# Matmul issue order in the RWKV chunk scores and chunk scan, and the PSUM layout of the scan's output sums

A Trainium2 kernel in Tile, reviewed for correctness before it was run.

## The reference

~~~python
import jax, jax.numpy as jnp
from jax import lax
import numpy as np
D_MODEL = 1024
BATCH = 1
SEQ = 512
DEPTH = 2
N_META = 16
D_CONV = D_MODEL
CONV_WIDTH = 31
D_RWKV = D_MODEL
HEAD_SIZE = 64
N_RWKV_HEADS = D_RWKV // HEAD_SIZE
RANK_W = 64
RANK_A = 64
RANK_G = 128
D_FF = 2816
LN_EPS = 1e-5
GN_EPS = 64e-5
ALPHA = (2 * DEPTH) ** 0.25
BETA = (8 * DEPTH) ** -0.25
RWKV_COLS = 3 * D_RWKV + RANK_W + RANK_A + RANK_G
N_IN = 2 * D_CONV + RWKV_COLS + 2 * D_MODEL
kernel_name = "hybrid_conformer_rwkv7_macaron_deepnorm"
def _layer_norm(x, g, b, eps=LN_EPS):
    xf = x.astype(jnp.float32)
    mu = jnp.mean(xf, axis=-1, keepdims=True)
    var = jnp.mean(jnp.square(xf - mu), axis=-1, keepdims=True)
    y = (xf - mu) * lax.rsqrt(var + eps)
    return (y * g.astype(jnp.float32) + b.astype(jnp.float32)).astype(x.dtype)
def _swiglu(x, wg, wu, wd):
    return (jax.nn.silu(x @ wg) * (x @ wu)) @ wd
def _shift(z):
    return jnp.pad(z, ((0, 0), (1, 0), (0, 0)))[:, :-1]
def _conv_branch(glu_a, glu_b, conv_w, conv_b, ln_g, ln_b, wo):
    u = glu_a * jax.nn.sigmoid(glu_b)
    kern = conv_w[:, None, :].astype(u.dtype)
    u = lax.conv_general_dilated(u, kern, window_strides=(1,),
                                 padding=[(CONV_WIDTH - 1, 0)],
                                 dimension_numbers=("NWC", "WIO", "NWC"),
                                 feature_group_count=D_CONV) + conv_b
    u = jax.nn.silu(_layer_norm(u, ln_g, ln_b))
    return u @ wo
def _rwkv7_scan(r, decay, k, v, kk, a):
    B, L, H, N = r.shape
    xs = tuple(jnp.moveaxis(t, 1, 0) for t in (r, decay, k, v, kk, a))
    def step(S, inp):
        r_t, w_t, k_t, v_t, kk_t, a_t = inp
        sa = jnp.einsum("bhvk,bhk->bhv", S, -kk_t)
        S = (S * w_t[:, :, None, :]
             + sa[..., None] * (kk_t * a_t)[:, :, None, :]
             + v_t[..., None] * k_t[:, :, None, :])
        y = jnp.einsum("bhvk,bhk->bhv", S, r_t)
        return S, y
    S0 = jnp.zeros((B, H, N, N), jnp.float32)
    _, ys = lax.scan(step, S0, xs)
    return jnp.moveaxis(ys, 0, 1)
def _rwkv_branch(zr, time_mix, w0, w_up, a0, a_up, g_up, k_k, k_a, r_k, lnx_g, lnx_b, wo):
    B, L, _ = zr.shape
    H, N = N_RWKV_HEADS, HEAD_SIZE
    zr = zr + (_shift(zr) - zr) * time_mix
    r, k, v, zw, za, zg = jnp.split(
        zr, np.cumsum([D_RWKV, D_RWKV, D_RWKV, RANK_W, RANK_A]).tolist(), axis=-1)
    w = -jax.nn.softplus(-(w0 + jnp.tanh(zw) @ w_up)) - 0.5
    decay = jnp.exp(-jnp.exp(w.astype(jnp.float32)))
    a = jax.nn.sigmoid(a0 + za @ a_up)
    g = jax.nn.sigmoid(zg) @ g_up
    kk = (k * k_k).reshape(B, L, H, N).astype(jnp.float32)
    kk = kk / jnp.maximum(jnp.linalg.norm(kk, axis=-1, keepdims=True), 1e-12)
    k = k * (1.0 + (a - 1.0) * k_a)
    hd = lambda t: t.reshape(B, L, H, N).astype(jnp.float32)
    rh, kh, vh, ah = hd(r), hd(k), hd(v), hd(a)
    y = _rwkv7_scan(rh, decay.reshape(B, L, H, N), kh, vh, kk, ah)
    mu = jnp.mean(y, axis=-1, keepdims=True)
    var = jnp.mean(jnp.square(y - mu), axis=-1, keepdims=True)
    y = ((y - mu) * lax.rsqrt(var + GN_EPS)).reshape(B, L, D_RWKV)
    y = y * lnx_g.astype(jnp.float32) + lnx_b.astype(jnp.float32)
    bonus = jnp.sum(rh * kh * r_k.astype(jnp.float32), axis=-1, keepdims=True) * vh
    y = (y + bonus.reshape(B, L, D_RWKV)).astype(zr.dtype) * g
    return y @ wo
def _mixer(x, w_in, time_mix, conv_w, conv_b, conv_ln_g, conv_ln_b, conv_wo,
           w0, w_up, a0, a_up, g_up, k_k, k_a, r_k, lnx_g, lnx_b, rwkv_wo, w_out):
    z = x @ w_in
    glu_a, glu_b, zr, gate_c, gate_r = jnp.split(
        z, np.cumsum([D_CONV, D_CONV, RWKV_COLS, D_MODEL]).tolist(), axis=-1)
    yc = _conv_branch(glu_a, glu_b, conv_w, conv_b, conv_ln_g, conv_ln_b, conv_wo)
    yr = _rwkv_branch(zr, time_mix, w0, w_up, a0, a_up, g_up, k_k, k_a, r_k,
                      lnx_g, lnx_b, rwkv_wo)
    h = jax.nn.sigmoid(gate_c) * yc + jax.nn.sigmoid(gate_r) * yr
    return h @ w_out
def setup_inputs(seed: int = 0) -> dict:
    key = jax.random.key(seed)
    ks = iter(jax.random.split(key, 40))
    nrm = lambda shape, s: jax.random.normal(next(ks), shape, jnp.float32) * s
    gain = lambda shape: 1.0 + nrm(shape, 0.02)
    D, F, Ld = D_MODEL, D_FF, DEPTH
    return {
        "x": nrm((BATCH, SEQ, D), 1.0),
        "meta_tokens": nrm((N_META, D), 1.0),
        "ln1_g": gain((Ld, D)), "ln1_b": nrm((Ld, D), 0.02),
        "ffn1_wg": nrm((Ld, D, F), D ** -0.5),
        "ffn1_wu": nrm((Ld, D, F), D ** -0.5),
        "ffn1_wd": nrm((Ld, F, D), F ** -0.5 * BETA),
        "w_in": nrm((Ld, D, N_IN), D ** -0.5),
        "time_mix": jax.random.uniform(next(ks), (Ld, RWKV_COLS), jnp.float32),
        "conv_w": nrm((Ld, CONV_WIDTH, D_CONV), CONV_WIDTH ** -0.5),
        "conv_b": nrm((Ld, D_CONV), 0.02),
        "conv_ln_g": gain((Ld, D_CONV)), "conv_ln_b": nrm((Ld, D_CONV), 0.02),
        "conv_wo": nrm((Ld, D_CONV, D), D_CONV ** -0.5),
        "w0": jax.random.uniform(next(ks), (Ld, D_RWKV), jnp.float32, -6.0, 1.0),
        "w_up": nrm((Ld, RANK_W, D_RWKV), 0.5 * RANK_W ** -0.5),
        "a0": nrm((Ld, D_RWKV), 0.1),
        "a_up": nrm((Ld, RANK_A, D_RWKV), RANK_A ** -0.5),
        "g_up": nrm((Ld, RANK_G, D_RWKV), RANK_G ** -0.5),
        "k_k": 0.85 + nrm((Ld, D_RWKV), 0.02),
        "k_a": gain((Ld, D_RWKV)),
        "r_k": nrm((Ld, N_RWKV_HEADS, HEAD_SIZE), 0.1),
        "lnx_g": gain((Ld, D_RWKV)), "lnx_b": nrm((Ld, D_RWKV), 0.02),
        "rwkv_wo": nrm((Ld, D_RWKV, D), D_RWKV ** -0.5),
        "w_out": nrm((Ld, D, D), D ** -0.5 * BETA),
        "ln2_g": gain((Ld, D)), "ln2_b": nrm((Ld, D), 0.02),
        "ffn2_wg": nrm((Ld, D, F), D ** -0.5),
        "ffn2_wu": nrm((Ld, D, F), D ** -0.5),
        "ffn2_wd": nrm((Ld, F, D), F ** -0.5 * BETA),
        "ln3_g": gain((Ld, D)), "ln3_b": nrm((Ld, D), 0.02),
    }
def reference(x, meta_tokens, ln1_g, ln1_b, ffn1_wg, ffn1_wu, ffn1_wd, w_in, time_mix,
              conv_w, conv_b, conv_ln_g, conv_ln_b, conv_wo, w0, w_up, a0, a_up, g_up,
              k_k, k_a, r_k, lnx_g, lnx_b, rwkv_wo, w_out, ln2_g, ln2_b,
              ffn2_wg, ffn2_wu, ffn2_wd, ln3_g, ln3_b):
    B = x.shape[0]
    meta = jnp.broadcast_to(meta_tokens.astype(x.dtype)[None], (B, N_META, D_MODEL))
    h = jnp.concatenate([meta, x], axis=1)
    for l in range(DEPTH):
        h = _layer_norm(ALPHA * h + 0.5 * _swiglu(h, ffn1_wg[l], ffn1_wu[l], ffn1_wd[l]),
                        ln1_g[l], ln1_b[l])
        m = _mixer(h, w_in[l], time_mix[l], conv_w[l], conv_b[l], conv_ln_g[l],
                   conv_ln_b[l], conv_wo[l], w0[l], w_up[l], a0[l], a_up[l], g_up[l],
                   k_k[l], k_a[l], r_k[l], lnx_g[l], lnx_b[l], rwkv_wo[l], w_out[l])
        h = _layer_norm(ALPHA * h + m, ln2_g[l], ln2_b[l])
        h = _layer_norm(ALPHA * h + 0.5 * _swiglu(h, ffn2_wg[l], ffn2_wu[l], ffn2_wd[l]),
                        ln3_g[l], ln3_b[l])
    return h[:, N_META:]
_drawn_inputs = setup_inputs
def setup_inputs(seed=0):
    import zlib
    import numpy as np
    out = dict(_drawn_inputs(seed))
    spreads = {}
    factors = {'conv_b': 8.0,
     'conv_ln_g': 8.0,
     'conv_ln_b': 8.0,
     'w_up': 8.0,
     'a0': 8.0,
     'k_k': 8.0,
     'k_a': 8.0,
     'lnx_g': 8.0,
     'lnx_b': 8.0}
    for name, (base, spread) in spreads.items():
        noise = np.random.default_rng([zlib.crc32(name.encode()), seed]).standard_normal(out[name].shape)
        drawn = base * np.exp(spread * noise) if base else spread * noise
        out[name] = __import__('jax').numpy.asarray(drawn.astype(out[name].dtype))
    for name, factor in factors.items():
        out[name] = (out[name] * factor).astype(out[name].dtype)
    return out
~~~

## The kernel before

This version passed the check below.

Parts that the change does not touch are left out, as marked.

~~~python
from contextlib import ExitStack
import concourse.bass as bass
import concourse.tile as tile
from concourse import mybir
from concourse.masks import make_identity
F32 = mybir.dt.float32
F32R = mybir.dt.float32r
I32 = mybir.dt.int32
AF = mybir.ActivationFunctionType
ALU = mybir.AluOpType
AX = mybir.AxisListType
PSUM = bass.MemoryType.PSUM
DRAM = bass.MemoryType.DRAM
P = 128
D = 1024
KT = D // P
SEQ = 512
NM = 16
T = NM + SEQ
DEPTH = 2
F = 2816
FT = F // P
FH = FT // 2
TAPS = 31
HS = 64
C = 64
NCH = SEQ // C
LN_EPS = 1e-5
GN_EPS = 64e-5
ALPHA = (2 * DEPTH) ** 0.25
DECAY = 0.6065306597126334
REUSE = "tile"
WB = (2, 2)
XW = (2, 2)
XF = 4
TAIL = 3
JTAIL = 4
HEAD = 2
LOTS = (2, 2, 2, 1)
LOW = [(j, o) for o in range(8) for j in (0, 2)] + [(1, o) for o in range(8)]
NORMB = "ch"
GNACT = ()
YR = (0, 3, 6)
CV = (0, 4, 7, 8)
YRLATE = 1
BEHIND = None
CLATE = 16
W0 = 2
CV0 = 2
GQ = 1
JSQ = 2
DMACOLS = ()
G3 = 3
G3L = 0
POST_LATE = 0
SC_LATE = 50
CUTA = 1
CUTD = 1
CUTS = 2
CVL = 1
YQ = (3,)
JHEAD = 2
BONB = 1
SQ = 1
AEARLY = 0
AHEAD = (1, 2)
B4 = 4
TMP = 2
FILL = ((0, 0, 0, 0, 0, 0), 2, (0, 0, 0, 0, 0, 2), (5, 5, 7, 7), ((0, 0, 0, 0, 0, 1), (0, 0, 0, 0, 0, 0)))
CONV_LATE = 4000
CONV_CUT = 1
POST = 1
NEWTON = 1
LB = 4
START = (2, 0)
META = (1, 7)
VECS = ["ln1_g", "ln1_b", "conv_b", "conv_ln_g", "conv_ln_b", "w0", "a0", "k_k", "k_a",
        "r_k", "lnx_g", "lnx_b", "ln2_g", "ln2_b", "ln3_g", "ln3_b"]
class Trunk:
    def __init__(self, ctx, tc, ins, out):
        self.ctx, self.tc, self.nc, self.d, self.out = ctx, tc, tc.nc, ins, out
    def nosync(self, later, earlier):
        self.tc.add_manual_dep(
# ... lines 84 to 89 left out
    def wunit(self, *srcs, dst=None, dma=False):
        srcs = [s if isinstance(s, tuple) else (slice(0, P), s) for s in srcs]
        kt = srcs[0][1].shape[1]
        raw = self.wp.tile([P, KT, P], F32, name="w_raw", bufs=WB[0])
        if dst is None:
            pool, bufs = self.wring[self.wi % len(self.wring)]
            self.wi += 1
            dst = [pool.tile([P, KT, P], F32R, name=x, bufs=bufs) for x in ("w_hi", "w_lo")]
# ... lines 98 to 149 left out
    def enter(self, name, **kw):
        pool = self.tc.tile_pool(name=name, bufs=1, reuse_waits=REUSE, **kw)
        return pool, pool.__enter__()
    @staticmethod
    def leave(pool):
        pool.__exit__(None, None, None)
    def mac1(self, pm, w, x, s, nk, xk=0, first=True, last=True):
        hi, lo = w
        xh, xl = x
# ... lines 159 to 164 left out
    def halves(self, x, t0, n):
        return x[:, t0:t0 + 2 * n].rearrange("p (h n) -> p h n", h=2)
    def mac(self, pm, w, x, t0, n, nk, wk=0, xk=0, first=True, last=True):
        hi, lo = w
        xh, xl = x
# ... lines 170 to 178 left out
    def setup(self):
        nc, tc, ctx = self.nc, self.tc, self.ctx
        cp = self.cp = ctx.enter_context(tc.tile_pool(name="const", bufs=1))
        self.lp = ctx.enter_context(tc.tile_pool(name="layer", bufs=2))
        self.wp = ctx.enter_context(tc.tile_pool(name="weights", bufs=3))
        self.w0 = (self.wp, WB[1])
        self.dp = ctx.enter_context(tc.tile_pool(name="scratch", bufs=1, space=DRAM))
        self.ident = cp.tile([P, P], F32, name="ident")
        make_identity(nc, self.ident)
        self.ones = cp.tile([P, P], F32, name="ones")
        nc.vector.memset(self.ones, 1.0 / D)
        self.bones = cp.tile([P, P], F32, name="bones")
# ... lines 191 to 193 left out
        self.msk = cp.tile([P, 2, C], F32, name="msk")
        nc.vector.memset(self.msk, 1.0)
        self.msk0 = cp.tile([NM, 2, NM], F32, name="msk0")
# ... lines 197 to 205 left out
        self.mskb = cp.tile([C, 3 * NM], F32, name="mskb")
# ... lines 207 to 211 left out
        self.smask = cp.tile([P, T], F32, name="smask")
# ... lines 213 to 215 left out
        self.eps = cp.tile([P, 1], F32, name="eps")
        nc.vector.memset(self.eps, LN_EPS)
        self.e1 = [cp.tile([P, T + 1], F32, name=f"e1_{i}") for i in range(2)]
# ... lines 219 to 221 left out
        self.xh = cp.tile([P, KT, T], F32R, name="xh")
        self.xl = cp.tile([P, KT, T], F32R, name="xl")
# ... lines 224 to 252 left out
    def layer_vectors(self, l, room, mm):
# ... lines 254 to 264 left out
        vec = lp.tile([P, P], F32, name="vec")
# ... lines 266 to 269 left out
        tm = lp.tile([P, 26], F32, name="tm")
        nc.scalar.copy(tm, ps[:, P:P + 26])
        omtm = lp.tile([P, 26], F32, name="omtm")
# ... lines 273 to 277 left out
        cw = lp.tile([P, KT, TAPS], F32, name="cw")
        nc.scalar.mul(cw.rearrange("p o t -> p (o t)"), ps[:, :KT * TAPS], 0.5)
        v8 = lambda x: vec[:, VECS.index(x) * KT:(VECS.index(x) + 1) * KT]
        nkk = lp.tile([P, KT], F32, name="nkk")
        nc.vector.tensor_scalar_mul(nkk, v8("k_k"), -1.0)
        omka = lp.tile([P, KT], F32, name="omka")
        nc.vector.tensor_scalar(omka, v8("k_a"), -0.5, 1.0,
                                op0=ALU.mult, op1=ALU.add)
        half = lp.tile([P, 2, KT], F32, name="half")
# ... lines 287 to 294 left out
    def rsqrt(self, x, np_, n):
        nc = self.nc
        y, t = (self.mp.tile([P, 16], F32, name=f"rs{i}", bufs=2)[0:np_, 0:n] for i in range(2))
# ... lines 298 to 311 left out
    def layer_norm(self, h, y, ssum, t0, n, gname, bname, pool, st, dst, vec, silu=False):
# ... lines 313 to 318 left out
        for g in range(2):
# ... lines 320 to 322 left out
            sq = pool.tile([P, 4, 264], F32, name="ln_sq", bufs=2)
            nc.scalar.activation(sq[:, :, :n], yh[:, ks], AF.Square)
            sqs.append(sq)
        rstd = pool.tile([P, 264], F32, name="ln_rstd", bufs=2)
# ... lines 327 to 364 left out
    def ffn(self, l, which, t0, n, gname, bname, pre, final=False, head=None, extra=()):
# ... lines 366 to 371 left out
        def mm(name="mm", bufs=6):
            return pp.tile([P, 512], F32, name=name, bufs=bufs)
        def st():
            return mm("st", 2)
        def up(fc, f):
# ... lines 377 to 382 left out
            def evac(h, ps):
                g = fp.tile([P, 264], F32, name="g", bufs=3)[:, :n]
# ... lines 385 to 414 left out
        def room():
            nonlocal fpool, fp, y, ssum, hh, hl
            fpool, fp = self.enter(f"ffn{l}{which}")
            y = fp.tile([P, KT, T], F32, name="y")
            ssum = fp.tile([P, T], F32, name="ssum")
            hh, hl = (fp.tile([P, FH, T], F32R, name=x) for x in ("hh", "hl"))
            return y, ssum, lambda: fp.tile([P, 4, 264], F32, name="ln_sq", bufs=2).rearrange(
# ... lines 422 to 475 left out
    def fetch_ahead(self, l, which):
# ... lines 477 to 479 left out
        elif l + 1 < DEPTH or which == 0:
            l, which = (l, 2) if which == 0 else (l + 1, 1)
            for j in range(AHEAD[which - 1]):
                self.ahead.append(tuple(
                    self.wunit(self.d[f"ffn{which}_{x}"][l].rearrange("(k p) c -> p k c", p=P)
                               [:, :, j * P:(j + 1) * P]) for x in ("wg", "wu")))
    def store(self, y, t0, n, pool, mm):
        nc = self.nc
        for i in range(SEQ // P):
            a = t0 + i * P
            ot = pool.tile([P, D], F32, name="ot", bufs=2)
            for g in range(2):
                ps = mm()
                for o in range(4):
                    nc.tensor.transpose(ps[:, o * P:(o + 1) * P], y[:, 4 * g + o, a:a + P],
                                        self.ident)
                (nc.vector.tensor_copy, nc.scalar.copy)[g](ot[:, g * 512:(g + 1) * 512], ps)
            nc.sync.dma_start(out=self.out[0, i * P:(i + 1) * P, :], in_=ot)
    def mixer(self, l, last, pre, more):
# ... lines 499 to 501 left out
        dram = lambda name, shape: self.dp.tile(shape, F32, name=f"{name}{l}")
        self.ys = dram("yscr", [D, T])
        self.cs = dram("cscr", [D, T])
        self.bs = dram("bscr", [D, T])
        self.gs = dram("gscr", [2 * D, T])
# ... lines 507 to 515 left out
        first = [[pm[:, h, :T // 2] for h in range(2)] for pm in pms]
        first.append([pm[:, :T // 2] for pm in self.glu0])
        self.loaded = {0: self.ahead.pop()}
        pre = pre(lambda: self.sm("tr"))
        next(pre)
        for h in range(2):
            self.together([self.mac1(pm[h], w, self.x, slice(h * (T // 2), (h + 1) * (T // 2)), KT)
                           for w, pm in zip(self.ahead, first)])
            next(pre)
        self.ahead = []
# ... lines 526 to 529 left out
        for i in range(2):
            u = self.cvp.tile([P, TAPS - 1 + T], F32, name=f"cu{i}")
            nc.vector.memset(u[:, 0:TAPS - 1], 0.0)
            self.cu.append(u)
        fill = []
        for ct in range(KT):
# ... lines 536 to 541 left out
        def prep(q, fills):
            Q = {}
            for n, _ in zip(fills, self.prep(q, Q)):
                filler(n)
            return Q
        Q = prep(0, FILL[0])
# ... lines 548 to 553 left out
        N = prep(1, FILL[2])
        post = iter(())
        self.cuts = CUTS
        for q in range(4):
# ... lines 558 to 581 left out
            Q, N = N, prep(q + 2, FILL[4][q]) if q < 2 else None
# ... lines 583 to 590 left out
    def mm(self):
        return self.pp.tile([P, 2, 512], F32, name="mm", bufs=2)
    def sc(self):
        return self.pp.tile([P, 512], F32, name="sc", bufs=2)
# ... lines 595 to 614 left out
    def tmp(self, name="tmp", bufs=TMP, dt=F32):
        return self.mp.tile([P, T], dt, name=name, bufs=bufs)
    def mixer_begin(self, zs, filler):
# ... lines 618 to 631 left out
        acts = (lambda o: (AF.Sigmoid, self.v1("w0", o), 1.0),
                lambda o: (AF.Tanh, self.half[:, 0, o:o + 1], 0.5))
        up = [(d["w_up"], slice(0, 64)), (d["a_up"], slice(64, P))]
        w = self.wunit(*((r, u[self.l].rearrange("r (o c) -> r o c", c=P)) for u, r in up))
        bank = [self.sc, lambda: self.sm("tr"), self.sc, lambda: self.sm("ch")]
        if LB == 1:
            bank = [self.sc]
        self.bi = 0
        stage = {}
        def lowrank(w, x, o, r, dst, act=None):
            if act is None:
                t = self.tmp("v", 4) if o % 2 else mp.tile([P, NCH * 4, 32], F32, name="b4",
# ... lines 644 to 649 left out
            for h in range(2):
                s = slice(h * (T // 2), (h + 1) * (T // 2))
                pm = bank[self.bi % LB]()[:, :T // 2]
                self.bi += 1
# ... lines 654 to 662 left out
        todo = [[lambda o=o, r=r, act=act, dst=dst: lowrank(w, x, o, r, dst, act)
                 for o in range(KT)]
                for (_, r), act, dst in zip(up, acts, (self.ds, self.as_))]
        todo.append([lambda o=o: lowrank(wg, xg, o, slice(0, P), self.ggs) for o in range(KT)])
        for j, o in LOW:
            todo[j][o]()
        filler(START[1])
        self.sb = mp.tile([P, NCH, 4, 2 * C], F32, name="sb")
        self.ut = mp.tile([P, NCH * 4, C], F32, name="ut")
# ... lines 672 to 676 left out
        self.dd = mp.tile([P, NCH * 4, C], F32, name="dd")
# ... lines 678 to 695 left out
    def conv(self, ct):
# ... lines 697 to 700 left out
        acc = cvp.tile([P, T], F32, name="cacc", bufs=1)
        after = None
        for j in range(TAPS):
# ... lines 704 to 707 left out
            else:
                tap = nc.vector.scalar_tensor_tensor(y, x, w, y, op0=ALU.mult, op1=ALU.add)
                if after is not None:
                    self.nosync(tap, after)
                    after = None
                if j == TAPS - CLATE and ct == KT - 1:
                    yield
                    after = self.normed
        nc.sync.dma_start(out=self.cs[ct * P:(ct + 1) * P, a:], in_=acc[:, a:])
    def gate(self, o):
        pg = self.proj(50 + o if o < KT else 42 + o - KT)
# ... lines 719 to 722 left out
    def rows(self):
        return self.mp.tile([P, 2, 2, 2, T], F32, name="G", bufs=2)
    def prep(self, q, Q):
        Q.update({"G": self.rows(), "FB": [], "v": [],
                  "pc": self.mp.tile([P, 4, NCH + 1], F32, name="pc", bufs=2)})
        for p in range(2):
            yield from self.prep_pair(q, p, Q)
    def prep_pair(self, q, p, Q):
        nc, mp = self.nc, self.mp
        pc = Q["pc"]
        i = 2 * q + p
        cs = slice(i * P, (i + 1) * P)
        chunks = lambda x: x[:, NM:].rearrange("p (c t) -> p c t", t=C)
        G = Q["G"][:, p]
        FB = mp.tile([P, 2 * T], F32, name="FB", bufs=2)
        Q["FB"].append(FB)
        nk, r = G[:, 1, 0, :], G[:, 1, 1, :]
        kp = self.tmp("kp", 1)
# ... lines 741 to 743 left out
        cum = self.tmp("cum", 1)
        nc.sync.dma_start(out=cum, in_=self.ds[cs, :])
        a = self.tmp("a", 1)
        nc.sync.dma_start(out=a, in_=self.as_[cs, :])
        nc.vector.tensor_tensor_scan(cum, self.smask, cum, 0.0, op0=ALU.mult, op1=ALU.add)
        yield
        self.token_mix(self.proj(16 + i), i, r)
        if NORMB:
            pn = self.sc()
            p0 = self.sm(NORMB)
            tr = p0[:, NM:NM + 10]
        else:
            pn = self.mm()
            p0, pn = pn[:, 1], pn[:, 0]
            tr = p0[:, NM:NM + 10]
        for j in range(4):
            nc.tensor.matmul(tr[:, 2 * j:2 * j + 2], sq[:, NM + j * P:NM + (j + 1) * P],
                             self.bones[:, ::HS], start=True, stop=True)
        nc.tensor.matmul(tr[:, 8:10], sq[:, 0:P], self.bones[:, ::HS], start=True, stop=True)
        rs = mp.tile([P, 10], F32, name="rs", bufs=1)
        rx = self.tmp()[:, :4 * P].rearrange("p (j h v) -> p j h v", j=4, h=2)
        rx0 = mp.tile([P, P], F32, name="rx", bufs=1)[0:NM].rearrange("a (h v) -> a h v", h=2)
        nc.vector.tensor_scalar_max(rs, tr, 1e-24)
        rs = self.rsqrt(rs, P, 10)
        for np_, c0, c1, x in ((P, 0, 8, rx.rearrange("p j h v -> p (j h) v")),
                               (NM, 8, 10, rx0)):
            nc.scalar.copy(x, rs[0:np_, c0:c1, None].to_broadcast([np_, c1 - c0, HS]))
        for j in range(4):
            nc.tensor.transpose(pn[:, j * P:(j + 1) * P], rx[:, j], self.ident)
# ... lines 773 to 776 left out
        pi = mp.tile([P, 1 + NM + NCH * (C + 1)], F32, name="pi", bufs=1)
# ... lines 778 to 784 left out
        for h in range(2):
            nc.scalar.copy(pc[HS:P, 2 * p + h, :], pi[h * HS:(h + 1) * HS, NM::C + 1])
        def decayed(out, x, shift):
            nc.vector.tensor_tensor(out[:, 0:NM], x[:, 0:NM], pi[:, shift:shift + NM],
# ... lines 789 to 795 left out
        nc.vector.scalar_tensor_tensor(a, a, 1.0, nk, op0=ALU.add, op1=ALU.mult)
        fm = FB[:, 2 * NM:].rearrange("p (c f t) -> p c f t", f=2, t=C)
        for f, (x, m) in enumerate(((k2, 1.0), (a, -0.5))):
            for o, u, v in ((FB[:, f * NM:(f + 1) * NM], x[:, :NM], pinv[:, :NM]),
                            (fm[:, :, f, :], chunks(x), chunks(pinv))):
                if m == 1.0:
# ... lines 802 to 810 left out
        self.token_mix(self.proj(16 + 16 + i), 16 + i, v)
        Q["v"].append(v)
        rk = mp.tile([P, P], F32, name="rk", bufs=1)
        nc.scalar.activation(rk, self.bones, AF.Copy, scale=self.v1("r_k", i))
        bon = self.tmp()
        if BONB:
            for h in range(2):
                pn, s = self.sc()[:, :T // 2], slice(h * (T // 2), (h + 1) * (T // 2))
                nc.tensor.matmul(pn, rk, k2[:, s], start=True, stop=True)
                nc.vector.tensor_tensor(bon[:, s], v[:, s], pn, op=ALU.mult)
        else:
            pn = self.mm()
            for h in range(2):
                nc.tensor.matmul(pn[:, h, :T // 2], rk,
                                 k2[:, h * (T // 2):(h + 1) * (T // 2)], start=True, stop=True)
            nc.vector.tensor_tensor(self.tv(bon), self.tv(v), self.pv(pn), op=ALU.mult)
        nc.sync.dma_start(out=self.bs[i * P:(i + 1) * P, :], in_=bon)
        yield
    def sm(self, name):
        return self.pp.tile([P, 512], F32, name=name, bufs=1)
    def scores(self, q, Q):
        nc, mp = self.nc, self.mp
        G, FB, SB = Q["G"], Q["FB"], self.sb
        tr = self.sm("tr")
        for p in range(2):
            for f in range(2):
                nc.tensor.transpose(tr[0:NM, f * 256 + p * P:f * 256 + (p + 1) * P],
                                    FB[p][:, f * NM:(f + 1) * NM], self.ident)
        kb0 = self.small["kb"]
        nc.scalar.copy(kb0, tr[0:NM, :])
        Q["kb0"] = kb0.rearrange("p (f h v) -> p f h v", f=2, h=4)
        ps = [self.sc(), self.sc()]
        s0 = Q["s0"] = self.small["s"].rearrange(
            "a (e p f g t) -> a e p f g t", e=2, p=2, f=2, g=2)
        for e in range(2):
            p0 = ps[e][0:NM, 0:4 * 2 * NM].rearrange("a (p f x) -> a p f x", p=2, f=2)
            r = slice(HS * e, HS * e + HS)
            for p in range(2):
                for f in range(2):
                    nc.tensor.matmul(p0[:, p, f, :], FB[p][r, f * NM:(f + 1) * NM],
                                     G[r, p, 1, :, 0:NM], start=True, stop=True)
            nc.vector.tensor_tensor(s0[:, e].rearrange("a p f g t -> a (p f) g t"),
                                    ps[e][0:NM, 0:4 * 2 * NM]
                                    .rearrange("a (x g t) -> a x g t", g=2, t=NM),
                                    self.msk0[:, None].to_broadcast([NM, 4, 2, NM]), op=ALU.mult)
            nc.sync.dma_start(out=self.ms0[q, e::2].rearrange("h j t -> j h t"),
                              in_=s0[:, e, :, 1, 0, :])
        yield
        for c in range(NCH):
            cs = slice(NM + c * C, NM + (c + 1) * C)
            fs = slice(2 * cs.start, 2 * cs.stop)
            ps = [self.sc(), self.sc()]
            for p in range(2):
                nc.tensor.transpose(ps[0][:, 256 + p * P:256 + (p + 1) * P], FB[p][:, fs],
                                    self.ident)
            nc.scalar.copy(SB[:, c, :, C:2 * C],
                           ps[0][:, 256:512].rearrange("p (h v) -> p h v", h=4))
            U = self.ut[C:P, 4 * c:4 * c + 4, :]
            for e in range(2):
                r = slice(HS * e, HS * e + HS)
                for p in range(2):
                    nc.tensor.matmul(ps[e][:, p * P:(p + 1) * P], FB[p][r, fs],
                                     G[r, p, 1, :, cs], start=True, stop=True)
                pv = ps[e][:, 0:2 * P].rearrange("a (p f t) -> a p f t", p=2, f=2)
                nc.scalar.copy(U.rearrange("a (p e) t -> a p e t", e=2)[:, :, e], pv[C:P, :, 0, :])
                mask = self.msk[:, :, None].to_broadcast([P, 2, 2, C])
                nc.vector.tensor_tensor(SB[:, c, e::2, 0:C], pv[:, :, 1, :], mask[:, 1],
                                        op=ALU.mult)
                nc.vector.tensor_tensor(G[0:C, :, e, 0, cs], pv[0:C, :, 0, :], mask[0:C, 0],
                                        op=ALU.mult)
            nc.sync.dma_start(out=self.ms[q, 4 * c:4 * c + 4].rearrange("h j t -> j h t"), in_=U)
            yield
    def substitution(self, np_, load, cuts=1):
        nc, mp = self.nc, self.mp
        M, X, XT = (mp.tile([P, NM, NM], F32, name=x, bufs=1)[0:np_] for x in ("im", "ix", "it"))
        nc.gpsimd.memset(X, 0.0)
        nc.gpsimd.memset(X.rearrange("s t i -> s (t i)")[:, 0::NM + 1], 1.0)
        load(M)
        lots = [slice(i, i + np_ // cuts) for i in range(0, np_, np_ // cuts)]
        steps = []
        for j in range(NM - 1):
            w, k = NM - 1 - j, j + 1
            todo = []
            y = mp.tile([P, 64], F32, name="is", bufs=2)
            for r in lots:
                n = r.stop - r.start
                yv = y[r, 0:w * k].rearrange("s (t i) -> s t i", t=w)
                todo.append((X[r, j + 1:, 0:k], yv))
                steps.append(nc.vector.tensor_tensor(
                    yv, M[r, j, j + 1:, None].to_broadcast([n, w, k]),
                    X[r, j, None, 0:k].to_broadcast([n, w, k]), op=ALU.mult))
            for xv, yv in todo:
                steps.append(nc.vector.tensor_tensor(xv, xv, yv, op=ALU.add))
        for later, earlier in zip(steps[1:], steps):
            self.nosync(later, earlier)
        nc.scalar.copy(XT, X.rearrange("s t i -> s i t"))
        return X, XT
    def inverse(self, q, Q):
        nc, mp = self.nc, self.mp
        N = NCH * 4
        G, dd = Q["G"].rearrange("a p e f t -> a (p e) f t"), self.dd
        blocks = [slice(NM * b, NM * b + NM) for b in range(4)]
        def load(M):
            for b, r in enumerate(blocks):
# ... lines 915 to 917 left out
        for f in range(2):
            for b, r in enumerate(blocks):
                o = slice(C * (1 - f) + NM * b, C * (1 - f) + NM * b + NM)
                nc.sync.dma_start(out=dd[o, :, r], in_=self.xd[q, f, b * N:(b + 1) * N]
                                  .rearrange("s t i -> t s i"))
        W, S = 3 * NM, N // 4
        groups = []
        for g in range(2):
            t = mp.tile([P, NCH * 4, 32], F32, name="b4", bufs=B4)
            t = t[0:C].rearrange("p a b -> p (a b)")
            for u in range(2):
                i = 2 * g + u
                k = slice(i * S, (i + 1) * S)
                y = G[0:C, :, 1, NM + 2 * i * C:NM + 2 * (i + 1) * C].rearrange(
                    "a h (c t) -> a c h t", t=C)
                groups.append((self.ut[C:P, k], dd[C:P, k], dd[0:C, k], y,
                               t[:, u * S * W:(u + 1) * S * W].rearrange("p (s i) -> p s i", i=W)))
        bank = [self.sc, self.sc, lambda: self.sm("tr"), lambda: self.sm("ch")]
        for (U, d, dt, y, vt), ps in zip(groups, bank):
            ps = ps()
            for i in range(S):
                nc.tensor.matmul(ps[0:C, i * W:(i + 1) * W], U[:, i, :], d[:, i, 0:W],
                                 start=True, stop=True)
            nc.vector.tensor_tensor(vt, ps[0:C, 0:S * W].rearrange("p (s i) -> p s i", i=W),
                                    self.mskb[:, None, :].to_broadcast([C, S, W]), op=ALU.mult)
            nc.scalar.copy(y, dt.rearrange("a (c h) t -> a c h t", h=4))
        for b0 in range(1, 4):
            w = C - NM * b0
            for (U, d, dt, y, vt), ps in zip(groups, bank):
                ps = ps()
                for i in range(S):
                    x = dt[:, i] if b0 == 1 else y[:, i // 4, i % 4]
                    nc.tensor.matmul(ps[0:W, i * w:(i + 1) * w], vt[:, i, :], x[:, NM * b0:C],
                                     start=True, stop=True)
                pv = ps[:, 0:S * w].rearrange("p (c h t) -> p c h t", h=4, t=w)
                for b in range(b0, 4):
                    nc.scalar.copy(y[0:NM * b, :, :, NM * b:NM * b + NM],
                                   pv[0:NM * b, :, :, NM * (b - b0):NM * (b - b0) + NM])
    def new_state(self):
        return self.mp.tile([P, 4, HS], F32, name="sv", bufs=2)
    def meta_inverse(self, q, Q):
        nc = self.nc
        X, XT = self.substitution(4, lambda M: nc.sync.dma_start(out=M, in_=self.ms0[q]))
        nc.sync.dma_start(out=self.xs0[q], in_=XT)
        xt0 = self.mp.tile([P, 64], F32, name="xt", bufs=1)[0:NM].rearrange("a (s t) -> a s t", s=4)
        nc.sync.dma_start(out=xt0, in_=self.xs0[q].rearrange("s i t -> i s t"))
        Q["xt0"] = xt0
    def meta(self, q, Q):
        nc, pc, xt0 = self.nc, Q["pc"], Q["xt0"]
        hc = lambda x: x.rearrange("p (h v) -> p h v", h=4)
        tr = self.sm("tr")
        for p in range(2):
            nc.tensor.transpose(tr[0:NM, p * P:(p + 1) * P], Q["v"][p][:, 0:NM], self.ident)
        v0 = hc(self.small["v"])
        nc.scalar.copy(v0, hc(tr[0:NM, 0:256]))
        s0, kb0 = Q["s0"], Q["kb0"]
        ch = self.sm("ch")
        for h in range(4):
            nc.tensor.matmul(ch[0:NM, h * HS:(h + 1) * HS], s0[:, h % 2, h // 2, 0, 0, :],
                             v0[:, h, :], start=True, stop=True)
        sa0 = hc(self.small["u"])
        nc.scalar.copy(sa0, hc(ch[0:NM, 0:256]))
        ch = self.sm("ch")
        for h in range(4):
            nc.tensor.matmul(ch[0:NM, h * HS:(h + 1) * HS], xt0[:, h, :], sa0[:, h, :],
                             start=True, stop=True)
        nc.scalar.copy(sa0, hc(ch[0:NM, 0:256]))
        ch = self.sm("ch")
        self.pairs([(ch[HS:P, h * HS:(h + 1) * HS], kb0[:, 0, h, :], v0[:, h, :],
                     kb0[:, 1, h, :], sa0[:, h, :]) for h in range(4)])
        Q["sv"] = sv = self.mp.tile([P, 4, HS], F32, name="sv0", bufs=1)
        nc.vector.tensor_tensor(sv[HS:P], hc(ch[HS:P, 0:256]),
                                pc[HS:P, :, 0:1].to_broadcast([HS, 4, HS]), op=ALU.mult)
        Q["y0"] = None
        if not self.last:
            ch = self.sm("ch")
            self.pairs([(ch[0:NM, h * HS:(h + 1) * HS], s0[:, h % 2, h // 2, 0, 1, :], v0[:, h, :],
                         s0[:, h % 2, h // 2, 1, 1, :], sa0[:, h, :]) for h in range(4)])
            y0 = self.small[f"y{q % 3}"].rearrange("a (m h v) -> a m h v", m=1, h=4)
            nc.scalar.copy(y0[:, 0], hc(ch[0:NM, 0:256]))
            Q["y0"] = y0
    def scan(self, q, Q):
        nc, mp = self.nc, self.mp
        G, SB, pc, sv = Q["G"], self.sb, Q["pc"], Q["sv"]
        hc = lambda x: x.rearrange("p (h v) -> p h v", h=4)
        ysb = mp.tile([P, NCH * 4, 32], F32, name="b4", bufs=B4)
        ysb = ysb.rearrange("p a b -> p (a b)").rearrange("p (m h v) -> p m h v", m=4, h=4)
        Q["y"] = ysb
        for c in range(NCH):
            cs = slice(NM + c * C, NM + (c + 1) * C)
            left = lambda h: slice(h * HS, (h + 1) * HS)
            right = lambda h: slice(256 + h * HS, 256 + (h + 1) * HS)
            tr = self.sm("tr")
            for p in range(2):
                nc.tensor.transpose(tr[0:C, p * P:(p + 1) * P], Q["v"][p][:, cs], self.ident)
            nc.scalar.copy(sv[0:C], hc(tr[0:C, 0:256]))
            va, w = (mp.tile([P, 4, HS], F32, name=x, bufs=n) for x, n in (("va", 2), ("w0", W0)))
            nc.scalar.copy(va[0:C], hc(tr[0:C, 0:256]))
            for h in range(4):
                nc.tensor.matmul(tr[0:C, right(h)], G[:, h // 2, h % 2, 0, cs], sv[:, h, :],
                                 start=True, stop=True)
            nc.scalar.copy(w[0:C], hc(tr[0:C, 256:512]))
            for h in range(4):
                nc.tensor.matmul(tr[C:P, right(h)], G[0:C, h // 2, h % 2, 1, cs], w[0:C, h, :],
                                 start=True, stop=True)
            nc.scalar.copy(va[C:P], hc(tr[C:P, 256:512]))
            nsv = None
            ch = self.sm("ch")
            if c + 1 < NCH:
                for h in range(4):
                    nc.tensor.matmul(ch[HS:P, left(h)], SB[:, c, h, C:2 * C], va[:, h, :],
                                     start=True, stop=True)
                nsv = self.new_state()
                nc.vector.tensor_tensor(nsv[HS:P], hc(ch[HS:P, 0:256]), sv[HS:P], op=ALU.add)
                nc.vector.tensor_tensor(nsv[HS:P], nsv[HS:P],
                                        pc[HS:P, :, c + 1:c + 2].to_broadcast([HS, 4, HS]),
                                        op=ALU.mult)
            ro = C * (c % 2)
            self.pairs([(ch[ro:ro + C, right(h)], G[HS:P, h // 2, h % 2, 1, cs], sv[HS:P, h, :],
                         SB[:, c, h, 0:C], va[:, h, :]) for h in range(4)])
            nc.scalar.copy(ysb[ro:ro + C, c // 2], hc(ch[ro:ro + C, 256:512]))
            sv = nsv
            yield
    def pairs(self, items):
        prev = None
        for out, a1, b1, a2, b2 in items:
            m = self.nc.tensor.matmul(out, a1, b1, start=True, stop=False)
            if prev is not None:
                self.nosync(m, prev)
            prev = self.nc.tensor.matmul(out, a2, b2, start=False, stop=True)
            self.nosync(prev, m)
    def group_norm(self, y, np_, m):
        nc, mp = self.nc, self.mp
        g = 4 * m
        yv = y.rearrange("p m h v -> p (m h) v")
        st = mp.tile([P, 16], F32, name="gn_st", bufs=2)
        sq = mp.tile([P, NCH * 4, 32], F32, name="b4", bufs=B4)
        sq = sq.rearrange("p a b -> p (a b)").rearrange("p (g v) -> p g v", v=HS)
        sb = st[:np_, :g, None].to_broadcast([np_, g, HS])
        nc.vector.reduce_sum(st[:np_, :g], yv, axis=AX.X)
        if m in GNACT:
            mu = mp.tile([P, 16], F32, name="gn_mu", bufs=2)
            nc.vector.tensor_scalar_mul(mu, st, -1.0 / HS)
            for i in range(g):
                nc.scalar.activation(sq[:, i], yv[:, i], AF.Square, bias=mu[:, i:i + 1],
                                     accum_out=st[:, i:i + 1])
            nc.vector.tensor_scalar(st, st, 1.0 / HS, GN_EPS, op0=ALU.mult, op1=ALU.add)
            rstd = self.rsqrt(st, np_, g)
            nc.vector.tensor_tensor(mu, mu, rstd, op=ALU.mult)
            for i in range(g):
                nc.scalar.activation(yv[:, i], yv[:, i], AF.Identity, bias=mu[:, i:i + 1],
                                     scale=rstd[:, i:i + 1])
            return
        nc.vector.tensor_scalar_mul(st[:np_, :g], st[:np_, :g], 1.0 / HS)
# ... lines 1072 to 1079 left out
    def post(self, q, Q):
        nc, mp = self.nc, self.mp
        ysb, y0 = Q["y"], Q["y0"]
        a, parts = self.t0, []
        if q == 3:
            room = self.rows().rearrange("a p e f t -> a (p e f t)")
        for k in range(4):
            p, g = divmod(k, 2)
            if q < 3 and g == 0:
                if k == 0:
                    bufs = [mp.tile([P, NM + 2 * P], F32, name=x, bufs=1)
# ... lines 1091 to 1097 left out
            b, e = ((a, NM + 2 * P), (NM + 2 * P, T))[g]
            parts.append((p, 2 * q + p, g, b, e, *(x[:, 0:e - b] for x in bufs)))
        if q == 3:
            parts.sort(key=lambda x: x[2])
            for p, i, g, b, e, bon, gg, yf in parts:
                self.post_load(i, b, e, bon, gg)
            yield
            self.group_norm(ysb[:, 0:2], P, 2)
        else:
            self.group_norm(ysb, P, NCH // 2)
        yield
        if y0 is not None:
            self.group_norm(y0, NM, 1)
        yield
        for p, i, g, b, e, bon, gg, yf in parts:
            if q < 3:
                self.post_load(i, b, e, bon, gg)
            elif p == 0 and g:
                self.normed = self.group_norm(ysb[:, 2:4], P, 2)
                yield
                with self.tc.high_priority(offset=-CONV_LATE):
                    next(self.late, None)
            pt = self.sm("tr") if q < 3 or p == 0 and g else self.sm("ch") if g else self.sc()
            if g == 0 and y0 is not None:
                nc.tensor.transpose(pt[:, 0:NM], y0[:, 0, 2 * p:2 * p + 2, :], self.ident[:NM, :NM])
            for j in range(2):
                o = NM + (2 * g + j) * P - b
                nc.tensor.transpose(pt[:, o:o + P], ysb[:, 2 * g + j, 2 * p:2 * p + 2, :],
                                    self.ident)
            nc.scalar.activation(yf, pt[:, 0:e - b], AF.Identity,
# ... lines 1128 to 1133 left out
    def post_load(self, i, b, e, bon, gg):
        cs = slice(i * P, (i + 1) * P)
        self.nc.sync.dma_start(out=gg, in_=self.ggs[cs, b:e])
        self.nc.sync.dma_start(out=bon, in_=self.bs[cs, b:e])
    def mixer_end(self, wx):
        nc, tc, l = self.nc, self.tc, self.l
        t0, n = self.t0, self.n
        s = slice(t0, t0 + 2 * n)
        jpool, jp = self.enter(f"join{l}")
        ppool, pp = self.enter(f"join_ps{l}", space=PSUM)
        big = lambda name: jp.tile([P, KT, T], F32, name=name, bufs=1)
        parts = lambda name: [jp.tile([P, KT, T], F32R, name=name + x, bufs=1) for x in "hl"]
        tok = [slice(t0 + h * n, t0 + (h + 1) * n) for h in range(2)]
        self.ring(self.w0, *self.wx)
        def mm(name="mm", bufs=6):
            return pp.tile([P, 512], F32, name=name, bufs=bufs)
# ... lines 1150 to 1154 left out
        def gated(g0, wname, x, h, first):
            for os in ([range(JHEAD)] if first and JHEAD else []) + [
                    (o,) for o in range(JHEAD if first else 0, KT)]:
                items = []
                for o in os:
                    g = jp.tile([P, T], F32, name="g", bufs=2)
# ... lines 1161 to 1173 left out
        ssum = jp.tile([P, T], F32, name="ssum", bufs=1)
        for _ in range(JSQ):
            jp.tile([P, 4, 264], F32, name="ln_sq", bufs=2)
        h = big("h")
        csv = self.cs.rearrange("(o p) t -> p o t", p=P)
        yr = parts("r")
        yrv = self.ys.rearrange("(o p) t -> p o t", p=P)
        def fetch(a, b):
# ... lines 1182 to 1184 left out
            return load
        loads = [fetch(a, b) for a, b in zip(YR, YR[1:])]
        if BEHIND is not None:
            self.behind = loads[BEHIND]
        early = [unit("rwkv_wo", o) for o in range(JHEAD)]
        for a, b in zip(CV, CV[1:]):
            if a == CV[YRLATE]:
                fetch(KT - 2, KT)
# ... lines 1193 to 1197 left out
        for i in range(2):
            for _ in self.layer_norm(i, cv, ssum, t0, n, "conv_ln_g", "conv_ln_b", jp, st, yc,
                                     self.vec, silu=True):
                pass
        gated(0, "rwkv_wo", yr, h, True)
        y = big("a")
        for o in range(KT):
            nc.scalar.mul(y[:, o, s], self.xh[:, o, s].bitcast(F32), ALPHA)
            nc.vector.scalar_tensor_tensor(
                y[:, o, s], self.xl[:, o, s].bitcast(F32), ALPHA, y[:, o, s],
                op0=ALU.mult, op1=ALU.add)
        gated(KT, "conv_wo", yc, h, False)
        hp = parts("r")
        for o in range(KT):
# ... lines 1212 to 1217 left out
        ssum = jp.tile([P, T], F32, name="ssum", bufs=1)
# ... lines 1219 to 1247 left out
    def run(self, stages=None):
# ... lines 1249 to 1257 left out
        def head(mm, room):
            self.room = room
            tiles.append(self.fetch_x(0, room))
            self.turn_x(0, tiles[0], mm)
            tiles.append(self.fetch_x(1, room))
        def rest(st):
            yield
# ... lines 1265 to 1288 left out
_INS = ["x", "meta_tokens", "ln1_g", "ln1_b", "ffn1_wg", "ffn1_wu", "ffn1_wd", "w_in",
# ... lines 1290 to 1292 left out
def kernel(**inputs):
    import numpy as _np
    import concourse.bacc as _bacc
    from concourse.bass_utils import run_bass_kernel_spmd as _run
    nc = _bacc.Bacc("TRN2", target_bir_lowering=False, num_devices=1)
    arrays, aps = {}, {}
    for name in _INS:
        a = _np.ascontiguousarray(inputs[name])
        arrays[f"in_{name}_dram"] = a
        aps[name] = nc.dram_tensor(f"in_{name}_dram", a.shape, mybir.dt.from_np(a.dtype),
                                   kind="ExternalInput").ap()
    out = nc.dram_tensor("out_0_dram", (1, SEQ, D), F32, kind="ExternalOutput").ap()
# ... lines 1305 to 1309 left out
~~~

## The change

The change aims to let 64-row matmuls that use opposite halves of the PE array run back to back. In `scores` the four products of a chunk alternate between the two row halves and the two `sc` banks. In `scan` the solve products into `tr[C:P]` alternate with the state part of the output, which now accumulates in `ch[0:C]` before the `va` part is added. NoSync edges fix the issue order, one `start` opens the whole output bank half, and the result is copied to the proper half of `ysb` afterwards.

~~~diff
--- before.py
+++ after.py
@@ -865,13 +865,17 @@
                                     self.ident)
             nc.scalar.copy(SB[:, c, :, C:2 * C],
                            ps[0][:, 256:512].rearrange("p (h v) -> p h v", h=4))
             U = self.ut[C:P, 4 * c:4 * c + 4, :]
+            pairs = []
+            for p in range(2):
+                for e in range(2):
+                    r = slice(HS * e, HS * e + HS)
+                    pairs.append(nc.tensor.matmul(ps[e][:, p * P:(p + 1) * P], FB[p][r, fs],
+                                                  G[r, p, 1, :, cs], start=True, stop=True))
+            for later, earlier in zip(pairs[1:], pairs):
+                self.nosync(later, earlier)
             for e in range(2):
-                r = slice(HS * e, HS * e + HS)
-                for p in range(2):
-                    nc.tensor.matmul(ps[e][:, p * P:(p + 1) * P], FB[p][r, fs],
-                                     G[r, p, 1, :, cs], start=True, stop=True)
                 pv = ps[e][:, 0:2 * P].rearrange("a (p f t) -> a p f t", p=2, f=2)
                 nc.scalar.copy(U.rearrange("a (p e) t -> a p e t", e=2)[:, :, e], pv[C:P, :, 0, :])
                 mask = self.msk[:, :, None].to_broadcast([P, 2, 2, C])
                 nc.vector.tensor_tensor(SB[:, c, e::2, 0:C], pv[:, :, 1, :], mask[:, 1],
@@ -1016,27 +1020,34 @@
             for h in range(4):
                 nc.tensor.matmul(tr[0:C, right(h)], G[:, h // 2, h % 2, 0, cs], sv[:, h, :],
                                  start=True, stop=True)
             nc.scalar.copy(w[0:C], hc(tr[0:C, 256:512]))
+            ch = self.sm("ch")
+            chain = []
             for h in range(4):
-                nc.tensor.matmul(tr[C:P, right(h)], G[0:C, h // 2, h % 2, 1, cs], w[0:C, h, :],
-                                 start=True, stop=True)
+                chain.append(nc.tensor.matmul(tr[C:P, right(h)], G[0:C, h // 2, h % 2, 1, cs],
+                                              w[0:C, h, :], start=True, stop=True))
+                chain.append(nc.tensor.matmul(ch[0:C, right(h)], G[HS:P, h // 2, h % 2, 1, cs],
+                                              sv[HS:P, h, :], start=h == 0, stop=False,
+                                              skip_group_check=True))
             nc.scalar.copy(va[C:P], hc(tr[C:P, 256:512]))
             nsv = None
-            ch = self.sm("ch")
             if c + 1 < NCH:
                 for h in range(4):
                     nc.tensor.matmul(ch[HS:P, left(h)], SB[:, c, h, C:2 * C], va[:, h, :],
-                                     start=True, stop=True)
+                                     start=True, stop=True, skip_group_check=True)
                 nsv = self.new_state()
                 nc.vector.tensor_tensor(nsv[HS:P], hc(ch[HS:P, 0:256]), sv[HS:P], op=ALU.add)
                 nc.vector.tensor_tensor(nsv[HS:P], nsv[HS:P],
                                         pc[HS:P, :, c + 1:c + 2].to_broadcast([HS, 4, HS]),
                                         op=ALU.mult)
+            for h in range(4):
+                chain.append(nc.tensor.matmul(ch[0:C, right(h)], SB[:, c, h, 0:C], va[:, h, :],
+                                              start=False, stop=True, skip_group_check=True))
+            for later, earlier in zip(chain[1:], chain):
+                self.nosync(later, earlier)
             ro = C * (c % 2)
-            self.pairs([(ch[ro:ro + C, right(h)], G[HS:P, h // 2, h % 2, 1, cs], sv[HS:P, h, :],
-                         SB[:, c, h, 0:C], va[:, h, :]) for h in range(4)])
-            nc.scalar.copy(ysb[ro:ro + C, c // 2], hc(ch[ro:ro + C, 256:512]))
+            nc.scalar.copy(ysb[ro:ro + C, c // 2], hc(ch[0:C, 256:512]))
             sv = nsv
             yield
     def pairs(self, items):
         prev = None
~~~

## The check

The check is the build for the chip, then a run in the instruction-level simulator with its race detector on. The run must end, and the outputs must be finite and agree with the reference within bounds. The ways it can end:

A. it passes
B. a data race: two accesses to the same memory (SBUF, PSUM or DRAM) that nothing orders, a PSUM bank conflict among them
C. a semaphore race: a wait that different increments can meet, or an increment or clear that is not ordered with a wait and can change what the wait sees
D. deadlock or hang: instructions wait on each other for ever, whether the build finds the cycle, the simulator stops, or the run times out
E. NaN or inf turns up in an output or on the way
F. wrong values: finite, but they differ from the reference by more than the check allows
G. a read of memory that was never written or still holds another tile's data, or an access out of bounds
H. the build refuses the kernel: no space, an operand or instruction that the hardware rules do not allow, or a check of the builder such as low-precision accumulation
I. the chip stops the program with an error

## The review, before the run

**Accumulation bits in `ch` (highest risk).** The output of four heads goes to `ch[0:C, right(h)]`, which is partitions 0-63 and columns 256-511. Only h=0 has `start=h == 0`; h=1..3 are first written with `start=False`. The Trainium skill's PSUM page says a first matmul clears the bits of its whole 2 KiB bank on the 32-partition quadrants it writes, and that a later matmul overwrites where the bit is clear.

- `start` at h=0 clears quadrants 0 and 1 and sets columns 256-319.
- h=1..3 find clear bits in their own disjoint columns and overwrite.
- The second pass, `SB[:, c, h, 0:C], va[:, h, :]` with `start=False, stop=True`, finds every bit set and adds.

This needs h=0 first and all second-pass products after their first-pass partner. The `chain` list is `tr0, ch0, tr1, ch1, tr2, ch2, tr3, ch3`, then four final products, linked by `self.nosync(later, earlier)`. All are on one in-order engine.

**The state matmuls in between.** `ch[HS:P, left(h)]` uses `start=True` while the output sums are open. It writes partitions 64-127, quadrants 2 and 3, so it clears nothing in quadrants 0 and 1. The old code put odd chunks at `ro = 64`, where this `start` would have wiped open sums. The new code fixes the PSUM side at `ch[0:C]` for every chunk, which removes that case. `skip_group_check=True` is on every matmul into this bank.

**DVE read during open sums.** `nc.vector.tensor_tensor(nsv[HS:P], hc(ch[HS:P, 0:256]), ...)` reads `ch` between the two passes. It touches other quadrants than the open sums, and Tile orders same-bank accesses within a tile. The old even chunks had the same DVE read followed by PE writes to `ch[0:C]`.

**Slots of `ch` and `tr` (one each).** `tr1` now waits behind `ch0`, so this chunk's `tr` is held until `ch` is free. The previous `ch` holder ends with the `ysb` copy of chunk c-1, or with a step of `prep_pair`, `inverse`, `meta` or `post`. In the visible code these finish with their PSUM tile before they yield, so the new edges only point backwards and there is no cycle.

**Slots of `sc` (two).** `p1e0` into `ps[0]` now follows `p0e1`, the first write of `ps[1]`, so both slots must be held together. Before, `ps[1]` could in principle have taken over the slot of `ps[0]`. A deadlock needs another `sc` tile whose release depends on this chunk. The `bon` products, `post` and `inverse` each read their tile at once. `pn` in `prep_pair` has hidden lines after it.

**PE row tiles.** In `scores`, neighbours use rows 0-63 into bank `ps[0]` and rows 64-127 into `ps[1]`. In `scan`, the pair is rows 0-63 into `tr` partitions 64-127 against rows 64-127 into `ch` partitions 0-63. Different row tiles therefore never share a bank.

**`G` overwritten in place.** For e=1, `G[0:C, :, 1, 0, cs]` is written after the e=0 products read rows 0-63 of it. All four products now precede both writes, so the WAR order still holds.

**Shapes and partition shift.** `ch[0:C, 256:512]` gives [64, 4, 64], the shape of `ysb[ro:ro + C, c // 2]`. Odd chunks copy partitions 0-63 to 64-127 on ScalarE, as `pc[HS:P, ...]` from `pi[0:HS]` already does.

**Last chunk.** With c = 7 there are no state products. `ch[0:C]` still gets its eight matmuls and `sv = None` is not used again.

**Uninitialised reads.** The copy reads only columns 256-511 of partitions 0-63, all written. The DVE reads columns 0-255 of partitions 64-127, all written.

**Numerics.** Operands and the order of the two addends are unchanged.

The least trusted place is `start=h == 0` on sums that stay open across the state matmuls. It holds by quadrant arithmetic and by the chain.

A 0.82, B 0.03, C 0.01, D 0.04, E 0.01, F 0.04, G 0.02, H 0.03, I 0.00

Forecast: A

## The result

The version passed the check. It also gave the right result on a Trainium2 chip.

## Which parts matter

Each of these was run through the same check:

- the change without its part at lines 869 to 873 (from `for e in range(2):`) of the kernel before: passed the check
- the change without its part at lines 1029 to 1029 (from `start=True, stop=True)`) of the kernel before: passed the check

## Why

The version passed the check and gave the right result on a Trainium2 chip. The reasons below come from the code. The two partial runs narrow them at two places only.

**Four sums open at once in `ch[0:C]`.** The state parts are issued with `start=h == 0, stop=False`. The first one clears the bits of the bank for partitions 0-63 and writes columns 256-319. Heads 1 to 3 write columns 320-511, find clear bits and overwrite. The later products `SB[:, c, h, 0:C], va[:, h, :]` with `start=False` find the bits set and add. This matches the PSUM page of the Trainium skill: a start clears a whole bank over the quadrants written.

Three slips would break it, none of them run:
- `start=True` on every head: head 1 would clear head 0's bits, so head 0's `va` part would replace its state part.
- No start at all: the sums could add to an earlier `ch` tile's numbers.
- A head placed before head 0: head 0's start would clear its bits. The `chain` list puts head 0 first and every `va` product after all state parts.

**The state update in the same bank.** `ch[HS:P, left(h)]` has `start=True` while the output sums are open. It writes partitions 64-127, so it clears only quadrants 2 and 3. The sums stay in quadrants 0 and 1 for every chunk, because the change drops `ro` from the PSUM side and keeps it only in `ysb[ro:ro + C, c // 2]`. Keeping `ch[ro:ro + C, ...]` would put the sums of chunks 1, 3 and 5 under those starts (not run; chunk 7 has no state products).

The run without the change at line 1029 puts `start=True, stop=True)` back on these products, without `skip_group_check=True`. It passed. The check therefore does not need the flag there, which fits groups that are complete in their own quadrants. Whether the flag is needed on the output sums is not run.

**Reads during the open sums.** VectorE reads `ch[HS:P, 0:256]` while the output sums are unfinished. That is another pair of quadrants than the one TensorE adds into, and Tile tracks accesses within the tile. ScalarE's copy of `ch[0:C, 256:512]` comes after the last `va` product in the code and depends on it.

**Slots.** `tr` and `ch` have one slot each. In code order the previous chunk's copy into `ysb`, the last reader of that chunk's `ch`, stands before this chunk's first write of `ch`. Other code that uses the slot (`prep_pair`, `inverse`, `meta`, `post`) may come between two chunks, and then it too stands earlier in code order. The new edge makes the second product into `tr[C:P]` follow that first write, so, as far as the visible code shows, this chunk's `tr` waits on earlier code. The build and the run ended, which settles it for this kernel.

**Products in `scores`.** All four stand before both writes to `G[0:C, :, e, 0, cs]`. The write for e=1 lands in the rows and columns that the e=0 products read as `G[r, p, 1, :, cs]`. Moving that write ahead of the e=0 product for p=1 would feed it masked data (not run). The run with the old loop at lines 869 to 873 also passed, so the new order and its edges there are not needed for correctness.

**Row tiles.** Neighbouring half-row products go to different tiles, `ps[0]` and `ps[1]`, or `tr` and `ch`, and each tile has its own bank.

The evidence does not settle whether the `chain` edges are required or whether Tile would keep that order without them. It also shows no timing.

## On a chip

A simulator pass leaves open whether the silicon clears the bits by quadrant while other sums stay open, and whether concurrent half-row products collide in PSUM. The PSUM page of the Trainium skill reports the quadrant rule as measured on trn2, and says that TensorE writes from different row tiles of one tiling mode into one bank and quadrant collide: an error at four or more fp32 columns per product, silently wrong sums at one or two. The chip result given above is right, which contradicts neither, though nothing shown gives the number of chip runs.

## The review in hindsight

The forecast was right. The deciding step was the walk through the bits: "`start` at h=0 clears quadrants 0 and 1 and sets columns 256-319", followed by the point that the state products write "quadrants 2 and 3, so it clears nothing in quadrants 0 and 1". Noting that `ch[0:C]` is now used for odd chunks too closed the one case in which those starts would have reached the open sums.

Two statements need a limit. "`skip_group_check=True` is on every matmul into this bank" is true of the scan, but the run without the flag on the state products passed, so on those products the flag carries no weight. For the output sums that is not run. "Different row tiles therefore never share a bank" holds for the interleaved neighbours. `ch` as a whole still takes both 64-row products and full 128-row products, as it did before the change.

The slot argument for `sc` rested partly on lines left out above, and the review said so.

## What to carry to other kernels

When several accumulation groups share a PSUM bank, list for each start flag the quadrants it clears, and check that no open sum lies in them. Where one start on the first group is meant to serve groups in disjoint columns, check that it covers every quadrant those groups write, that it is issued before all of them, that each adding product comes after its own opening one, and that no other start reaches those quadrants before the last add. When a change keeps more tiles of few slots open together, place each tile's previous reader in code order and check that the new ordering edges point only backwards.
